# A change to a kernel

A Trainium2 kernel in raw Bass. Each change is traced through the code before it is run; then its result is given, and at the end why.

## The inputs

From the reference program:

~~~python
D_MODEL = 1024
BATCH = 1
SEQ = 256
DEPTH = 2
HEAD_DIM = 64
BRANCH_W = 384
N_BRANCHES = 3
RWKV_HEADS = BRANCH_W // HEAD_DIM
RWKV_W = RWKV_HEADS * HEAD_DIM
DECAY_LORA = 64
AAA_LORA = 64
GATE_LORA = 160
RWKV_GN_EPS = 64e-5
SB_HEADS = BRANCH_W // HEAD_DIM
SB_W = SB_HEADS * HEAD_DIM
MLA_HEADS = 6
MLA_Q_LORA = 256
MLA_KV_LORA = 128
MLA_NOPE_DIM = 64
MLA_ROPE_DIM = 32
MLA_V_DIM = 64
MLA_W = MLA_HEADS * MLA_V_DIM
ROPE_THETA = 10000.0
MAX_POS_OFFSET = 1024
D_FF = 2816
MACARON_WEIGHT = 0.5
Q_BLOCK = 128
NORM_EPS = 1e-6
N_ADA = 9
RWKV_COLS = 3 * RWKV_W + DECAY_LORA + AAA_LORA + GATE_LORA
REST_SPLITS = (SB_W, SB_W, SB_W, MLA_Q_LORA, MLA_KV_LORA, MLA_ROPE_DIM, N_BRANCHES * D_MODEL)
D_IN = RWKV_COLS + 3 * SB_W + MLA_Q_LORA + MLA_KV_LORA + MLA_ROPE_DIM + N_BRANCHES * D_MODEL
kernel_name = 'hybrid_rwkv7_stickbreak_mla_macaron_adaln'
~~~

The reference program's inputs, by name, type and shape:

~~~text
x: float32 [1, 256, 1024]
c: float32 [1, 1024]
positions: int32 [1, 256]
ada_w: float32 [2, 1024, 9216]
ada_b: float32 [2, 9216]
norm_g: float32 [2, 3, 1024]
ffn1_w_in: float32 [2, 1024, 5632]
ffn1_w_out: float32 [2, 2816, 1024]
mix_w_in: float32 [2, 1024, 6080]
rwkv_mu: float32 [2, 1440]
rwkv_w0: float32 [2, 384]
rwkv_w2: float32 [2, 64, 384]
rwkv_a0: float32 [2, 384]
rwkv_a2: float32 [2, 64, 384]
rwkv_g2: float32 [2, 160, 384]
rwkv_k_k: float32 [2, 384]
rwkv_k_a: float32 [2, 384]
rwkv_r_k: float32 [2, 6, 64]
rwkv_lnx_g: float32 [2, 384]
rwkv_lnx_b: float32 [2, 384]
mla_q_norm_g: float32 [2, 256]
mla_w_uq: float32 [2, 256, 576]
mla_kv_norm_g: float32 [2, 128]
mla_w_ukv: float32 [2, 128, 768]
branch_w: float32 [2, 3, 384, 1024]
mix_w_out: float32 [2, 1024, 1024]
ffn2_w_in: float32 [2, 1024, 5632]
ffn2_w_out: float32 [2, 2816, 1024]
final_norm_g: float32 [1024]
~~~

## The kernel

This version passes the check below. Parts that the changes do not touch are left out, as marked.

~~~python
from contextlib import ExitStack
import numpy as np
import concourse.bass as bass
from concourse import mybir
F32 = mybir.dt.float32
F32R = mybir.dt.float32r
I32 = mybir.dt.int32
ALU = mybir.AluOpType
ACT = mybir.ActivationFunctionType
AX_X = mybir.AxisListType.X
P = 128
DEPTH, D, T, F = 2, 1024, 256, 2816
KD, KF, TT = D // P, F // P, T // P
# ... lines 14 to 16 left out
Q_LORA, KV_LORA, ROPE, NOPE = 256, 128, 32, 64
# ... lines 18 to 28 left out
MLA_SCALE = (NOPE + ROPE) ** -0.5
NEG = -1e30
SLOT = 2048
FFN1_IN, FFN1_OUT = 0, 22
ATT_IN, RW_IN, GATE_IN = 33, 40, 46
BRANCH, MIX_OUT = 58, 63
FFN2_IN, FFN2_OUT = 67, 89
# ... lines 36 to 42 left out
SLOT_V, SLOT_KR = 36, 39
# ... lines 44 to 51 left out
V_ADA, V_NORM, V_MU, V_W0, V_A0, V_KK, V_KA, V_RK, V_LG, V_LB, V_QN, V_KVN, V_FN = (
    0, 72, 96, 108, 111, 114, 117, 120, 123, 126, 129, 131, 132)
N_VEC = 140
# ... lines 55 to 59 left out
def shape_constants():
# ... lines 61 to 68 left out
    half = ROPE // 2
# ... lines 70 to 79 left out
        out.append((r // (2 * b) == c // (2 * b)) & (r % (2 * b) < b) & (c % (2 * b) >= b))
# ... lines 81 to 93 stand in the diff
    "u_ready": 4, "gn_sub": 1, "gn_rinv": 1, "ya_final": 1, "ya_lo": 1, "mod_done":
    1, "br_used": 12, "merged": 4, "mg_lo": 4, "hid_ready": 44, "pb_zero": 1, "sb_min": 3, "mla_ke": 3,
# ... lines 96 to 100 left out
    "u_done": 4, "s_done": 3, "y_done": 4, "gn_mean": 1, "gn_stat": 1, "gn_rb": 1,
# ... lines 102 to 110 stand in the diff
Z_BANKS, S_BANK, Y_BANK = (4, 7), 4, 7
# ... lines 112 to 115 left out
def hybrid_trunk(nc, a, per_layer, tally):
    out_dram = a["out"]
    ctx = ExitStack()
    with ctx:
        ctx.enter_context(nc.allow_non_contiguous_dma(reason="vectors and column blocks"))
        def sb(name, shape, dt=F32):
            return ctx.enter_context(nc.sbuf_tensor(name, shape, dt))
# ... lines 123 to 128 left out
        wh = sb("wh", [P, 2, SLOT], F32R)
        wl = sb("wl", [P, 2, SLOT], F32R)
# ... lines 131 to 134 left out
        vec = sb("vec", [P, N_VEC])
        mod = sb("mod", [P, 6 * KD])
        gsc = sb("gsc", [P, 3, KD])
        gatec = sb("gate_cols", [P, 3 * KD])
        gbias = sb("gate_bias", [P, KD])
        phase("h_gap", 64)
        hh = sb("h_hi", [P, KD, T], F32R)
        hl = sb("h_lo", [P, KD, T], F32R)
        scr = sb("scr", [P, KD, T])
        cst = sb("cst", [P, N_CST])
        stat = sb("x_stat", [P, 4])
# ... lines 146 to 153 stand in the diff
        w_uq = w_mla[:, 0:2 * HEADS * P].rearrange("p (k h n) -> p k h n", k=2, h=HEADS)
# ... lines 155 to 163 left out
        onecol = cst[:, C_ONE * P:C_ONE * P + 1]
# ... lines 165 to 171 left out
        def at_(name, cols, dt=F32, off=None):
            if off is not None:
                cur[0] = off
            o = cur[0]
            cur[0] += cols * 4
            assert cur[0] <= room, (name, cur[0], room)
            names[name] = o
            return nc.alloc_sbuf_tensor_at(name, [P, cols], dt, offset=base + o)
        def v3(t, n):
            return t[:, :].rearrange("p (a b) -> p a b", a=n)
        hidh = v3(at_("hid_hi", KF * T, F32R, 0), KF)
# ... lines 183 to 188 stand in the diff
        qk = v3(at_("sb_qk", 6 * T, off=mix0), 6)
# ... lines 190 to 205 left out
        for t, name, off in ((sbz, "sb_z2", names["rw_m"] + 8 * T), (sbe, "sb_e2", names["rw_m"] + 20 * T),
                             (sbs, "sb_s2", names["mla_qT"])):
# ... lines 208 to 222 left out
        def chunks(name, off=None):
# ... lines 224 to 233 left out
        S = scr_all[:, 4 * BW:4 * BW + BW // 2].rearrange("p (c n) -> p c n", c=3)
        pb = scr_all[:, 0:4 * (T + 1)].rearrange("p (r a b) -> p r a b", r=2, a=2)
        lat_sq = scr_all[:, KD * T - 3 * T:KD * T].rearrange("p (a b) -> p a b", a=3)
        late = v3(at_("gates", 16 * T, off=names["rw_tok0"]), 16)
# ... lines 238 to 243 left out
        PS = ctx.enter_context(nc.psum_tensor("PS", [P, 8, 512], F32))
        def out_block(n, c):
# ... lines 246 to 252 stand in the diff
        tally.clear()
        times = [1]
        def sem(name):
            if name not in sems:
                sems[name] = ctx.enter_context(nc.semaphore(name))
            return sems[name]
        def one(name, n=1):
            tally[name] = tally.get(name, 0) + n * times[0]
            return sem(name), n
        def once(name, n=1):
            return sem(name), n
        def at(name, k, l=0):
            v = k + BEFORE.get(name, 0)
            return sem(name), l * per_layer.get(name, 0) + v
        def still(n):
            return 0
        def steps(eng, first, count, peel=0, tail=0):
            if eng is not nc.tensor:
                for s in range(first, first + count):
                    yield s, still
                return
            for s in range(first, first + peel):
                yield s, still
            rounds = (count - peel - tail) // 4
            at0 = first + peel
            times[0] = rounds
            with eng.Fori(0, rounds) as i:
                for u in range(4):
                    yield at0 + u, lambda n: i * n
            times[0] = 1
            for s in range(at0 + 4 * rounds, first + count):
                yield s, still
# ... lines 285 to 296 left out
        def loaded(s, o, l):
            q = s % 4
            per = sum(slot_dmas(v) for v in range(q, SLOTS, 4))
            per_round = slot_dmas(s)
            return sem(f"raw_loaded{q}"), l * (16 * per) + 16 * dmas_before(s) + o(16 * per_round)
# ... lines 302 to 317 left out
            def ada(n, o, l):
                if n >= 4 and not (l == 0 and n in EARLY):
                    sp.wait_ge(*at("ada_used", n - 3 + o(4), l))
                layer, group = ada_place(n, l)
                place, loaded_sem, _ = ada_home(n, l)
                sp.dma_start(place, wada[:, layer * N_ADA * KD + group * 4 + n % 4, :]).then_inc(loaded_sem, 16)
# ... lines 324 to 408 left out
        def _(act):
            def round_half(s, h, o, l):
                n = slot_size(s) // 2
                nc.scalar.activation(wh[:, s % 2, h * n:(h + 1) * n], raw[:, s % 4, h * n:(h + 1) * n],
                                     ACT.Copy).then_inc(*one("w_hi"))
            def round_w(s, o, l):
                act.wait_ge(*loaded(s, o, l))
                act.wait_ge(*at("w_used", s - 1 + o(4), l))
                for h in range(2):
# ... lines 418 to 451 stand in the diff
                    if s < s1 + 9 or (s == s1 + 9 and f == 0):
# ... lines 453 to 461 left out
                .then_inc(sem("c_ready"), 1)
# ... lines 463 to 483 stand in the diff
                                             ACT.Copy)
# ... lines 485 to 492 left out
                    ins.then_inc(*one("att_in"))
# ... lines 494 to 669 left out
                for s in range(BRANCH, FFN2_IN - 1):
# ... lines 671 to 675 left out
                    for i in range(4):
                        if i == 2:
                            round_w(s + 2, still, l)
# ... lines 679 to 690 stand in the diff
            def split_half(s, h, o, l):
                n = slot_size(s) // 2
                dve.wait_ge(*at("w_hi", 2 * s + h + 1 + o(8), l))
                V.tensor_tensor(wl[:, s % 2, h * n:(h + 1) * n], raw[:, s % 4, h * n:(h + 1) * n],
                                wh[:, s % 2, h * n:(h + 1) * n].bitcast(F32), ALU.subtract)\
                    .then_inc(*one("w_split"))
            def split(s, o, l):
                for h in range(2):
                    split_half(s, h, o, l)
# ... lines 700 to 732 stand in the diff
                V.tensor_tensor(gatec[:, cols], adac[:, 48 + n * KD:48 + (n + 1) * KD], bias, ALU.add)
# ... lines 734 to 737 left out
            def ada_bias(n):
                c0 = V_ADA + (3 * n + 2) * KD
# ... lines 740 to 754 stand in the diff
                        split(s + 2, o, l)
                    if 1 <= j <= 8:
                        ada((37, 79)[f] + j, o, l)
            def ada(n, o, l, inc=one):
                q, gr = n % 4, n // 4
                place, loaded_sem, value = ada_home(n, l)
                dve.wait_ge(loaded_sem, value)
                col = ADA_COL.get(gr, 4 * (gr % 16)) + q
                V.scalar_tensor_tensor(place, place, 1.0, crow[:, :], ALU.mult, ALU.mult,
                                       accum_out=adac[:, col:col + 1]).then_inc(*inc("ada_used"))
# ... lines 765 to 773 left out
            def head(l):
                dve.wait_ge(sem("vec_loaded"), 16 * (l + 1))
                V.tensor_scalar(omka[:, :], vec[:, V_KA:V_KA + 3], -1.0, 1.0, ALU.mult, ALU.add)
# ... lines 777 to 782 stand in the diff
            V.memset(gneps[:, :], GN_EPS)
            V.memset(one_b[:, :], 1.0).then_inc(sem("cols_set"), 1)
            dve.wait_ge(sem("c_ready"), 1)
            for n in range(16):
                if n == 10:
                    norm_root(0, 0, once)
# ... lines 789 to 814 stand in the diff
                seen = cst[:, C_SEEN:C_SEEN + 3 * P].unsqueeze(1).broadcast_to([P, 2, 3 * P])
# ... lines 816 to 823 left out
                    V.scalar_tensor_tensor(sbs[c], sbz[c], 0.0, sbe[c], ALU.max, ALU.add).then_inc(*one("sb_sp"))
                def sb_lw(c):
                    dve.wait_ge(*at("sb_summed", c + 1, l))
                    V.tensor_tensor(sbz[c], sbz[c], PS[:, 2 * c:2 * c + 2, 0:384], ALU.subtract).then_inc(*one("sb_lw"))
# ... lines 828 to 839 left out
                dve.wait_ge(sem("rope_ready"), 1)
# ... lines 841 to 1024 left out
                def merge(n, i):
                    dve.wait_ge(*(at("br_done", (0, 4, 7)[n] + i + 1, l) if n == 0 or i < 3 else
                                  at("w_used", BRANCH + (3, 5)[n - 1], l)))
                    ps = PS[:, BR_BANKS[n] + i, :].rearrange("p (a b) -> p a b", a=2)
# ... lines 1029 to 1038 left out
                def merged_lo(i):
                    dve.wait_ge(*at("mg_hi", i + 1, l))
                    V.tensor_tensor(hl[:, 2 * i:2 * i + 2, :], mg[:, 2 * i:2 * i + 2, :],
                                    hh[:, 2 * i:2 * i + 2, :].bitcast(F32), ALU.subtract).then_inc(*one("mg_lo"))
                split(BRANCH + 2, still, l)
                mod_part(l, 44, 48)
                scales(2)
# ... lines 1046 to 1051 stand in the diff
                merge(1, 0)
# ... lines 1053 to 1065 left out
                merged_lo(2)
# ... lines 1067 to 1085 stand in the diff
            G = nc.gpsimd
            def ffn(l, f):
                s0 = FFN1_IN if f == 0 else FFN2_IN
                for s, o in steps(pool, s0, KF):
                    j = s - s0
                    pool.wait_ge(*at("hf_ready", f * KF + j + 1 + o(4), l))
                    dh = hidh[:, bass.ds(o(4) + j, 1), :].rearrange("p a b -> p (a b)")
                    dl = hidl[:, bass.ds(o(4) + j, 1), :].rearrange("p a b -> p (a b)")
                    pool.sem_inc(sem("pool_on"), 1)
                    G.tensor_copy(dh, hf[:, j % 2, :])
# ... lines 1096 to 1106 stand in the diff
                r6 = slice(NOPE, P)
# ... lines 1108 to 1134 left out
                G.tensor_scalar(cosT[r6, :], ang[r6, 1, :], -2.0, 1.0, ALU.mult, ALU.add).then_inc(sem("rope_ready"), 1)
                pool.drain()
            for l in range(DEPTH):
# ... lines 1138 to 1141 left out
                pool.sem_inc(sem("pool_on"), 1)
# ... lines 1143 to 1149 stand in the diff
                    pool.wait_ge(*at("pb_ready", e + 1, l))
                    for i in range(2):
                        c = 10 + i if e == 0 else 2 * e - 2 + i
                        G.tensor_tensor(m[:, c, :], pb[:, e % 2, i, 0:T], pb[:, e % 2, i, 1:T + 1],
                                        ALU.subtract).then_inc(*one("shift_d"))
# ... lines 1155 to 1159 left out
                for b in range(5):
                    for tt in range(TT):
# ... lines 1162 to 1164 left out
                        G.tensor_tensor(X[tt], AT[tt], chunk_mask(LEVELS[b]), ALU.mult).then_inc(*one("X_ready"))
# ... lines 1166 to 1169 left out
        def _(pe):
            M = nc.tensor.matmul
            def mm3(out, wsl, rhs_h, rhs_l, start, stop):
# ... lines 1173 to 1192 stand in the diff
                    w0 = (half * KD + k) * n
                    last = mm3(PS[0:n, b, col:col + T], (s % 2, slice(w0, w0 + n)), hh[:, k, :], hl[:, k, :],
                               k == 0, k == KD - 1)
                return last
            def split_ready(s, half, o, l):
                pe.wait_ge(*at("w_split", 2 * s + half + 1 + o(8), l))
            def out_slot(n, s, first, last_, rows, l, o):
                def product(k, c, start, stop):
                    w0 = k * D + c * P
# ... lines 1202 to 1215 left out
                ins.then_inc(*one("w_used"))
            def tok_mm(out, k, t, wsl):
                ts = slice(t * P, (t + 1) * P)
                w = (slice(None),) + wsl
# ... lines 1220 to 1256 stand in the diff
            for name in ("w_used", "lora_done"):
                pe.sem_inc(sem(name), BEFORE[name])
            pe.wait_ge(sem("id_loaded"), 16)
            pe.wait_ge(sem("c_loaded"), 16)
# ... lines 1261 to 1272 stand in the diff
                        for t in range(TT):
                            col = t if c < 2 else 2 + t
# ... lines 1275 to 1300 stand in the diff
                        r = slice(64 * h, 64 * h + 64)
# ... lines 1302 to 1306 left out
                def sb_sum(c):
                    pe.wait_ge(*at("sb_sp", c + 1, l))
                    for h in range(2):
                        b = 2 * c + h
                        s0, s1 = sbs[c][:, h, 0:T], sbs[c][:, h, T:384]
# ... lines 1312 to 1334 left out
                            in_tile(s + half, 0, 7, half * T).then_inc(*one("w_used"))
# ... lines 1336 to 1338 left out
                    in_tile(s, 1, 7, T).then_inc(*one("w_used"))
# ... lines 1340 to 1614 left out
                for kb in range(9):
# ... lines 1616 to 1622 left out
                    w0 = (kb % 2) * D
                    for c in range(KD):
# ... lines 1625 to 1627 left out
                        if c == KD - 1 and (kb % 2 or kb == 8):
                            ins.then_inc(*one("w_used"))
# ... lines 1630 to 1632 left out
                for i in range(4):
# ... lines 1634 to 1642 stand in the diff
    mu = np.zeros((DEPTH, 12 * P), np.float32)
# ... lines 1644 to 1699 left out
~~~

## The check

Each version is built for the chip and then run in the instruction-level simulator with its race detector on. The run must end, and the outputs must be finite and agree with the reference within bounds. A version can fail by a data race, a semaphore race, a deadlock, NaN or inf, wrong values, a read of memory that it has not written, or a refusal by the build. The simulator fills memory that was never written with NaN and refuses most reads of bytes that still belong to an earlier tile.

## Change 1, to the kernel above

~~~diff
--- before.py
+++ after.py
@@ -81,13 +81,14 @@
     out += [seen, np.zeros((P, P)), seen]
     return np.concatenate([x.astype(np.float32) for x in out], axis=1)
 PER_LAYER = {
-    "w_hi": 200, "hh_ready": 24, "sil_ready": 44, "rt_ready": 3, "rinv_ready": 3, "rb_done": 3,
+    "w_hi": 200, "hh_ready": 8, "sil_ready": 44, "tg_ready": 44, "uh_ready": 24, "ul_ready": 24, "gs_ready": 3,
+    "xd_ready": 24, "xg_ready": 8, "rms_ready": 3, "qk_scaled": 3, "rt_ready": 3, "rinv_ready": 3, "rb_done": 3,
     "att_in": 7, "sb_ln": 3, "pb_ready": 6, "sb_w": 3, "sb_yh": 3, "mla_sq": 1, "mla_rt":
     1, "mla_kv_ready": 2, "mla_qn": 3, "mla_sc": 2, "mla_exp": 2, "mla_p": 6, "mla_yh": 3,
     "lora_in": 1, "kk_sq": 1, "w_gate": 3, "wa_ready": 3, "kk_rt": 1, "e_neg": 1, "e_cum": 1,
     "e_prev": 1, "g_ready": 1, "tok_ready": 4, "z_ready": 10, "wt_ready": 2, "ya_ready": 4, "gn_sq":
-    1, "gn_rt": 1, "ya_hi": 1, "gate_ready": 12, "mg_hi": 4, "w_split": 200, "t_ready": 24,
-    "h_ready": 24, "hf_ready": 44, "ada_used": 72, "x_ready": 24, "sq_ready": 24, "sq_added": 3, "ss_done": 3, "mod_mid": 1, "sb_sp": 3, "sb_lw":
+    1, "gn_rt": 1, "ya_hi": 1, "gate_ready": 12, "mg_hi": 4, "w_split": 200, "t_ready": 8,
+    "h_ready": 8, "hf_ready": 44, "ada_used": 72, "sq_ready": 24, "sq_added": 3, "ss_done": 3, "mod_mid": 1, "sb_sp": 3, "sb_lw":
     3, "sb_yl": 3, "shifted": 12, "mla_rinv": 1, "mla_lat": 3, "mla_qr": 3, "mla_sub": 2, "mla_pr":
     2, "mla_yl": 3, "kk_max": 1, "cum_ready": 1, "kk_rinv": 1, "bon_in": 1, "tilde": 1, "S_ready":
     4, "bon_ready": 1, "a_ready": 10, "T_ready": 12, "tm_ready": 10, "G_ready": 2, "u0_done": 2, "ys_done": 4,
@@ -102,9 +103,21 @@
     "br_done": 10, "sw_ready": 1,
 }
 BEFORE = {"w_split": 7, "w_used": 2, "hf_ready": 4, "hid_ready": 2, "gate_ready": 0, "lora_done": 1, "sq_ready": 8,
-          "sq_added": 1, "ss_done": 1, "rt_ready": 1, "rinv_ready": 1, "rb_done": 1}
+          "sq_added": 1, "ss_done": 1, "rt_ready": 1, "rinv_ready": 1, "rb_done": 1, "rms_ready": 1}
 LAST_BANK = (2, 0, 2)
-SUM_BANK, RMS_BANK = 3, 1
+NORM_BANK = (4, 6, 4, 4)
+BLOCK_DONE = (1, 1, 2, 2, 3, 3, 4)
+UT = T + 2
+UW = T + 64
+def glu_banks(f, j):
+    if j == 2:
+        return (5, 6)
+    if j < 2:
+        return ((0, 1), (2, 3))[(f + j) % 2]
+    return ((2, 3), (0, 1))[j % 2]
+def glu_freed(f, j):
+    return (1 + f, 2)[j - 3] if j < 5 else j - 1
+ATT_BANKS = ((0, 1), (2, 3), (4, 5), 7, 4, 5, 6)
 BR_BANKS = (0, 4, 0)
 ADA_ORDER = {4: 6, 5: 7, 6: 8, 7: 9, 8: 12, 9: 4, 10: 5, 11: 13, 12: 14, 13: 15, 14: 10, 15: 11, 20: 16, 21: 17}
 ADA_COL = {4: 16, 5: 20, 6: 24, 7: 28, 8: 32, 11: 36, 12: 40, 13: 44, 9: 48, 10: 52, 14: 56, 15: 60, 20: 64, 21: 68}
@@ -146,8 +159,9 @@
         omka = sb("omka", [P, 3])
         mla_stat = sb("mla_stat", [P, 2, 12])
         hstat = sb("hstat", [P, 2, 12])
-        cols = sb("small_cols", [P, 6])
-        epsb, gneps, one_b, warm, warm_rt, warm_exp = (cols[:, i:i + 1] for i in range(6))
+        cols = sb("small_cols", [P, 7])
+        epsb, gneps, one_b, warm, warm_rt, warm_exp, warm_silu = (cols[:, i:i + 1] for i in range(7))
+        shift_cols = sb("shift_cols", [P, 4, 2])
         lora = sb("lora", [P, BW])
         lora_g = sb("lora_g", [P, 2, BW])
         w_mla = sb("w_mla", [P, 3 * HEADS * P])
@@ -183,6 +197,12 @@
         hidl = v3(at_("hid_lo", KF * T, F32R), KF)
         sil = v3(at_("sil", 2 * T), 2)
         hf = v3(at_("hf", 2 * T), 2)
+        xg = v3(at_("x_scaled", KD * T, off=names["sil"]), KD)
+        rms = at_("rms", T)[:, :]
+        rms2 = rms.unsqueeze(1).broadcast_to([P, 2, T])
+        tg = at_("glu_in", 4 * T)[:, :].rearrange("p (r h n) -> p r h n", r=2, h=2)
+        uh = v3(at_("u_hi", KD * UW, F32R, 122 * 512), KD)
+        ul = v3(at_("u_lo", KD * UW, F32R), KD)
         yh = v3(at_("y_hi", 9 * T, F32R, 0), 9)
         yl = v3(at_("y_lo", 9 * T, F32R), 9)
         mix0 = cur[0]
@@ -246,7 +266,11 @@
             if c == KD - 1:
                 return PS[:, LAST_BANK[n], 0:T]
             return PS[:, 4 + c // 2, (c % 2) * T:(c % 2 + 1) * T]
-        rms = PS[:, RMS_BANK, 0:T]
+        def rms_row(n):
+            return PS[:, NORM_BANK[n], T:2 * T]
+        def pair(banks, lo, hi):
+            b0, b1 = banks
+            return PS[:, b0:b1 + 1:b1 - b0, lo:hi]
         def bank(b):
             return PS[:, b, :]
         sems = {}
@@ -418,34 +442,64 @@
                     round_half(s, h, o, l)
             def root_table():
                 nc.scalar.activation(warm[:, :], one_b[:, :], ACT.Sqrt)
-            def norm_stats(l, n, inc=one):
+            def x_done(l, n, c):
+                act.wait_ge(*at("xd_ready", KD * (n - 1) + c + 1, l))
+            def squares(l, n, inc=one):
                 for c in range(KD):
                     if n:
-                        act.wait_ge(*at("x_ready", (n - 1) * KD + c + 1, l))
+                        x_done(l, n, c)
                     nc.scalar.activation(scr[:, c, :], x[:, c, :], ACT.Square).then_inc(*inc("sq_ready"))
+            def root(l, n, inc=one):
                 act.wait_ge(*at("ss_done", n, l))
-                nc.scalar.activation(stat[:, 0:2], PS[:, SUM_BANK, 0:2], ACT.Sqrt, scale=1.0 / D,
+                nc.scalar.activation(stat[:, 0:2], PS[:, NORM_BANK[n], 0:2], ACT.Sqrt, scale=1.0 / D,
                                      bias=epsb[:, 0:1]).then_inc(*inc("rt_ready"))
-            def norm(l, n, s):
-                act.wait_ge(*loaded(s, still, l))
-                act.wait_ge(*at("w_used", s - 1, l))
-                round_half(s, 0, still, l)
+            def keep_rms(l, n, inc=one):
+                act.wait_ge(*at("rb_done", n, l))
+                nc.scalar.activation(rms, rms_row(n), ACT.Copy).then_inc(*inc("rms_ready"))
+            def u_shift(l, n):
+                act.wait_ge(*at("gs_ready", n + 1, l))
+                sh = 2 * (n % 3) * KD
+                nc.scalar.activation(uh[:, :, T:UT], mod[:, sh:sh + KD].unsqueeze(2).broadcast_to([P, KD, 2]), ACT.Copy)
+            def u_hi(l, n, c):
+                if n:
+                    x_done(l, n, c)
+                nc.scalar.activation(uh[:, c, 0:T], x[:, c, :], ACT.Copy, scale=gsc[:, n % 3, c:c + 1])\
+                    .then_inc(*one("uh_ready"))
+            def between(l, n, s, ls):
+                act.wait_ge(*at("out_done", 4 * (n - 1) + 1, l))
+                u_shift(l, n)
                 for c in range(KD):
-                    if c == 4:
-                        round_half(s, 1, still, l)
-                    act.wait_ge(*at("t_ready", n * KD + c + 1, l))
-                    sh = 2 * n * KD + c
-                    nc.scalar.activation(hh[:, c, :], scr[:, c, :], ACT.Identity,
-                                         bias=mod[:, sh:sh + 1]).then_inc(*one("hh_ready"))
+                    u_hi(l, n, c)
+                round_w(s + 1, still, ls)
+                squares(l, n)
+            def glu_gate(l, f, j):
+                q = j % 2
+                act.wait_ge(*at("tg_ready", f * KF + j + 1, l))
+                nc.scalar.activation(shift_cols[:, q, :], pair(glu_banks(f, j), T, T + 1).rearrange("p a b -> p (a b)"),
+                                     ACT.Copy)
+                act.drain()
+                act.wait_ge(*at("hf_ready", f * KF + j - 1, l))
+                nc.scalar.activation(sil[:, q, :], tg[:, q, 0, :], ACT.Silu, bias=shift_cols[:, q, 0:1])\
+                    .then_inc(*one("sil_ready"))
             def ffn(l, f):
                 s0, s1 = (FFN1_IN, FFN1_OUT) if f == 0 else (FFN2_IN, FFN2_OUT)
-                for s, o in steps(act, s0, KF):
-                    j = s - s0
-                    round_w(s + 2, o, l)
-                    act.wait_ge(*at("w_used", s + 1 + o(4), l))
-                    act.wait_ge(*at("hf_ready", f * KF + j - 1 + o(4), l))
-                    nc.scalar.activation(sil[:, j % 2, :], PS[:, j % 4, 0:T], ACT.Silu)\
-                        .then_inc(*one("sil_ready"))
+                late = l or f
+                for j in range(KF):
+                    s = s0 + j
+                    act.wait_ge(*loaded(s + 2, still, l))
+                    act.wait_ge(*at("w_used", s + 1, l))
+                    round_half(s + 2, 0, still, l)
+                    if j == 1 and late:
+                        keep_rms(l, 2 * f)
+                    if j > 1 or not late:
+                        glu_gate(l, f, j)
+                    round_half(s + 2, 1, still, l)
+                    if j == 0 and late:
+                        root(l, 2 * f)
+                        nc.scalar.activation(warm_silu[:, :], one_b[:, :], ACT.Silu)
+                    if j == 1 and late:
+                        glu_gate(l, f, 0)
+                        glu_gate(l, f, 1)
                 for s, o in steps(act, s1, 11, peel=1, tail=2):
                     if s == s1 + 9:
                         root_table()
@@ -463,21 +517,49 @@
             act.wait_ge(sem("cols_set"), 1)
             root_table()
             act.wait_ge(sem("x_loaded"), 16)
-            norm_stats(0, 0, inc=once)
+            squares(0, 0, inc=once)
+            root(0, 0, inc=once)
+            keep_rms(0, 0, inc=once)
             round_w(0, still, 0)
+            u_shift(0, 0)
+            for c in range(KD):
+                u_hi(0, 0, c)
+            round_w(1, still, 0)
             for l in range(DEPTH):
-                norm(l, 0, 1)
                 ffn(l, 0)
-                norm_stats(l, 1)
-                norm(l, 1, ATT_IN + 1)
-                for s in range(ATT_IN, RW_IN):
+                between(l, 1, ATT_IN, l)
+                round_w(ATT_IN + 2, still, l)
+                act.wait_ge(sem("rope_ready"), 1)
+                for c in range(KD):
+                    nc.scalar.activation(xg[:, c, :], x[:, c, :], ACT.Copy, scale=gsc[:, 1, c:c + 1])\
+                        .then_inc(*one("xg_ready"))
+                root(l, 1)
+                act.wait_ge(*loaded(SLOT_V, still, l))
+                act.wait_ge(*at("w_used", SLOT_V - 1, l))
+                round_half(SLOT_V, 0, still, l)
+                keep_rms(l, 1)
+                round_half(SLOT_V, 1, still, l)
+                for c in range(KD):
+                    if c == 4:
+                        act.wait_ge(*loaded(SLOT_V + 1, still, l))
+                        act.wait_ge(*at("w_used", SLOT_V, l))
+                    if c in (4, 6):
+                        round_half(SLOT_V + 1, (c - 4) // 2, still, l)
+                    act.wait_ge(*at("t_ready", c + 1, l))
+                    sh = 2 * KD + c
+                    nc.scalar.activation(hh[:, c, :], scr[:, c, :], ACT.Identity,
+                                         bias=mod[:, sh:sh + 1]).then_inc(*one("hh_ready"))
+                for i in range(3):
+                    act.wait_ge(*at("qk_scaled", i + 1, l))
+                    for h in range(2):
+                        v = qk[:, 2 * i + h, :]
+                        ins = nc.scalar.activation(v, v, ACT.Identity, bias=shift_cols[:, i, h:h + 1])
+                    ins.then_inc(*one("att_in"))
+                for s in range(SLOT_V, RW_IN):
                     i = s - ATT_IN
                     act.wait_ge(*at("w_used", s + 1, l))
-                    b = bank(i)
-                    if i < 3:
-                        ins = nc.scalar.activation(qk[:, 2 * i:2 * i + 2, :].rearrange("p a b -> p (a b)"), b,
-                                                   ACT.Copy)
-                    elif s == SLOT_V:
+                    b = bank(ATT_BANKS[i])
+                    if s == SLOT_V:
                         ins = nc.scalar.activation(vs[:, :, 0:256], b.rearrange("p (t n) -> p t n", t=2), ACT.Copy)
                     elif i == 4:
                         nc.scalar.activation(vs[:, :, 256:384], b[:, 0:256].rearrange("p (t n) -> p t n", t=2),
@@ -679,12 +761,13 @@
                         act.wait_ge(*at("merged", i + 1, l))
                         nc.scalar.activation(hh[:, 2 * i:2 * i + 2, :], mg[:, 2 * i:2 * i + 2, :], ACT.Copy)\
                             .then_inc(*one("mg_hi"))
-                norm_stats(l, 2)
-                norm(l, 2, FFN2_IN + 1)
+                between(l, 2, FFN2_IN, l)
                 ffn(l, 1)
                 if l + 1 < DEPTH:
                     round_w(0, still, l + 1)
-                norm_stats(l, 3)
+                    between(l, 3, 0, l + 1)
+            squares(DEPTH - 1, 3)
+            root(DEPTH - 1, 3)
         @block.vector
         def _(dve):
             V = nc.vector
@@ -700,33 +783,44 @@
             def norm_root(l, n, inc=one):
                 dve.wait_ge(*at("rt_ready", n, l))
                 V.reciprocal(stat[:, 2:4], stat[:, 0:2]).then_inc(*inc("rinv_ready"))
-            def norm(l, n):
-                def lo(c):
-                    dve.wait_ge(*at("hh_ready", n * KD + c + 1, l))
-                    sh = 2 * n * KD + c
-                    V.scalar_tensor_tensor(hl[:, c, :], scr[:, c, :], mod[:, sh:sh + 1],
-                                           hh[:, c, :].bitcast(F32), ALU.add, ALU.subtract)\
-                        .then_inc(*one("h_ready"))
-                dve.wait_ge(*at("rb_done", n, l))
-                for c in range(KD + 2):
-                    if c < KD:
-                        V.scalar_tensor_tensor(scr[:, c, :], x[:, c, :], gsc[:, n, c:c + 1], rms,
-                                               ALU.mult, ALU.mult).then_inc(*one("t_ready"))
-                    if c >= 2:
-                        lo(c - 2)
-            def evac_out(l, n, s, ls):
-                if ls < DEPTH:
-                    split_half(s, 0, still, ls)
+            def x_block(l, n, c):
+                dve.wait_ge(*(at("out_done", 4 * (n - 1) + BLOCK_DONE[c], l) if c < KD - 1 else
+                              at("w_used", (FFN1_OUT + 11, MIX_OUT + 4, FFN2_OUT + 11)[n - 1], l)))
+                gc = (n - 1) * KD + c
+                V.scalar_tensor_tensor(x[:, c, :], out_block(n - 1, c), gatec[:, gc:gc + 1], x[:, c, :],
+                                       ALU.mult, ALU.add).then_inc(*one("xd_ready"))
+            def u_lo(l, n, c):
+                dve.wait_ge(*at("uh_ready", n * KD + c + 1, l))
+                if c == 0:
+                    sh = 2 * (n % 3) * KD
+                    V.tensor_tensor(ul[:, :, T:UT], mod[:, sh:sh + KD].unsqueeze(2).broadcast_to([P, KD, 2]),
+                                    uh[:, :, T:UT].bitcast(F32), ALU.subtract)
+                V.scalar_tensor_tensor(ul[:, c, 0:T], x[:, c, :], gsc[:, n % 3, c:c + 1], uh[:, c, 0:T].bitcast(F32),
+                                       ALU.mult, ALU.subtract).then_inc(*one("ul_ready"))
+            def between(l, n, s, ls):
+                split_half(s, 0, still, ls)
+                x_block(l, n, 0)
+                x_block(l, n, 1)
+                split_half(s, 1, still, ls)
+                x_block(l, n, 2)
+                x_block(l, n, 3)
                 for c in range(KD):
-                    if c < KD - 1:
-                        dve.wait_ge(*at("out_done", 4 * n + (1, 1, 2, 2, 3, 3, 4)[c], l))
-                    else:
-                        dve.wait_ge(*at("w_used", (FFN1_OUT + 11, MIX_OUT + 4, FFN2_OUT + 11)[n], l))
-                    gc = n * KD + c
-                    V.scalar_tensor_tensor(x[:, c, :], out_block(n, c), gatec[:, gc:gc + 1], x[:, c, :],
-                                           ALU.mult, ALU.add).then_inc(*one("x_ready"))
-                if ls < DEPTH:
-                    split_half(s, 1, still, ls)
+                    u_lo(l, n, c)
+                    if c < 4:
+                        x_block(l, n, c + 4)
+                split(s + 1, still, ls)
+            def glu_scale(l, f, j):
+                dve.wait_ge(*at("w_used", (FFN1_IN, FFN2_IN)[f] + j + 1, l))
+                if j == 0:
+                    dve.wait_ge(*at("rms_ready", 2 * f, l))
+                if j > 1:
+                    dve.wait_ge(*at("hf_ready", f * KF + j - 1, l))
+                V.tensor_tensor(tg[:, j % 2], pair(glu_banks(f, j), 0, T), rms2, ALU.mult).then_inc(*one("tg_ready"))
+            def glu_out(l, f, j):
+                dve.wait_ge(*at("sil_ready", f * KF + j + 1, l))
+                dve.wait_ge(*at("hid_ready", f * KF + j - 1, l))
+                V.scalar_tensor_tensor(hf[:, j % 2, :], tg[:, j % 2, 1, :], shift_cols[:, j % 2, 1:2], sil[:, j % 2, :],
+                                       ALU.add, ALU.mult).then_inc(*one("hf_ready"))
             def gate_scale(n, bias):
                 dve.drain()
                 cols = slice(n * KD, (n + 1) * KD)
@@ -740,15 +834,25 @@
                 return vec[:, c0:c0 + KD]
             def ffn(l, f):
                 s0, s1 = (FFN1_IN, FFN1_OUT) if f == 0 else (FFN2_IN, FFN2_OUT)
-                for s, o in steps(dve, s0, KF, *((0, 0), (4, 2))[f]):
-                    j = s - s0
-                    split(s + 2, o, l)
-                    dve.wait_ge(*at("sil_ready", f * KF + j + 1 + o(4), l))
-                    dve.wait_ge(*at("hid_ready", f * KF + j - 1 + o(4), l))
-                    V.tensor_tensor(hf[:, j % 2, :], PS[:, j % 4, T:2 * T], sil[:, j % 2, :], ALU.mult)\
-                        .then_inc(*one("hf_ready"))
+                late = l or f
+                for j in range(KF):
+                    s = s0 + j
+                    if j > 1 or not late:
+                        glu_scale(l, f, j)
+                        split_half(s + 2, 0, still, l)
+                        glu_out(l, f, j)
+                        split_half(s + 2, 1, still, l)
+                    else:
+                        split(s + 2, still, l)
+                    if j == 0 and late:
+                        norm_root(l, 2 * f)
+                    if j == 1 and late:
+                        for v in range(2):
+                            glu_scale(l, f, v)
+                        for v in range(2):
+                            glu_out(l, f, v)
                     if f == 0 or 4 <= j < 20:
-                        ada((16, 60)[f] + j, o, l)
+                        ada((16, 60)[f] + j, still, l)
                 for s, o in steps(dve, s1, 11, peel=1, tail=2):
                     j = s - s1
                     if j < 9:
@@ -777,6 +881,7 @@
                 mod_part(l, 0, 16)
                 scales(0)
                 dve.drain()
+                dve.sem_inc(*one("gs_ready"))
             for name in ("w_split", "hf_ready"):
                 dve.sem_inc(sem(name), BEFORE[name])
             V.memset(epsb[:, :], EPS)
@@ -789,26 +894,50 @@
                 if n == 15:
                     split(0, still, 0)
                 ada(n, still, 0, inc=once)
+            head(0)
+            for c in range(KD):
+                u_lo(0, 0, c)
+            split(1, still, 0)
             for l in range(DEPTH):
-                if l:
-                    norm_root(l, 0)
-                else:
-                    head(0)
-                norm(l, 0)
-                split(1, still, l)
                 ffn(l, 0)
                 mod_part(l, 16, 32)
                 scales(1)
                 gate_scale(0, ada_bias(0))
-                evac_out(l, 0, ATT_IN, l)
+                dve.sem_inc(*one("gs_ready"))
+                between(l, 1, ATT_IN, l)
+                def qk_scale(i):
+                    dve.wait_ge(*at("w_used", ATT_IN + i + 1, l))
+                    if i == 0:
+                        dve.wait_ge(*at("rms_ready", 1, l))
+                    V.tensor_copy(shift_cols[:, i, :], pair(ATT_BANKS[i], T, T + 1).rearrange("p a b -> p (a b)"))
+                    V.tensor_tensor(qk[:, 2 * i:2 * i + 2, :], pair(ATT_BANKS[i], 0, T), rms2, ALU.mult)\
+                        .then_inc(*one("qk_scaled"))
+                def h_lo(c):
+                    dve.wait_ge(*at("hh_ready", c + 1, l))
+                    sh = 2 * KD + c
+                    V.scalar_tensor_tensor(hl[:, c, :], scr[:, c, :], mod[:, sh:sh + 1],
+                                           hh[:, c, :].bitcast(F32), ALU.add, ALU.subtract).then_inc(*one("h_ready"))
+                ada(46, still, l)
+                split(ATT_IN + 2, still, l)
                 norm_root(l, 1)
-                norm(l, 1)
-                split(ATT_IN + 1, still, l)
-                ada(46, still, l)
+                split_half(SLOT_V, 0, still, l)
+                qk_scale(0)
+                qk_scale(1)
+                split_half(SLOT_V, 1, still, l)
+                for c in range(4):
+                    h_lo(c)
+                split_half(SLOT_V + 1, 0, still, l)
+                h_lo(4)
+                qk_scale(2)
+                h_lo(5)
+                split_half(SLOT_V + 1, 1, still, l)
+                h_lo(6)
+                h_lo(7)
                 ada(47, still, l)
-                for s in range(ATT_IN, RW_IN - 1):
-                    split(s + 2, still, l)
-                    ada(48 + s - ATT_IN, still, l)
+                for s in range(SLOT_V + 2, RW_IN + 1):
+                    split(s, still, l)
+                    ada(48 + 2 * (s - SLOT_V - 2), still, l)
+                    ada(49 + 2 * (s - SLOT_V - 2), still, l)
                 dve.drain()
                 V.tensor_tensor(mod[:, 32:44], adac[:, 32:44], vec[:, V_ADA + 48:V_ADA + 60], ALU.add)\
                     .then_inc(*one("mod_mid"))
@@ -1046,6 +1175,7 @@
                 V.tensor_copy(gbias[:, :], ada_bias(2))
                 gate_scale(1, ada_bias(1))
                 dve.sem_inc(*one("mod_done"))
+                dve.sem_inc(*one("gs_ready"))
                 for i in range(4):
                     merge(0, i)
                 split(BRANCH + 3, still, l)
@@ -1067,19 +1197,18 @@
                 merged_lo(3)
                 for s in range(MIX_OUT + 2, FFN2_IN):
                     split(s, still, l)
-                evac_out(l, 1, FFN2_IN, l)
-                norm_root(l, 2)
-                norm(l, 2)
-                split(FFN2_IN + 1, still, l)
+                between(l, 2, FFN2_IN, l)
                 ffn(l, 1)
                 gate_scale(2, gbias[:, :])
                 if l + 1 < DEPTH:
                     head(l + 1)
-                evac_out(l, 2, 0, l + 1)
+                    between(l, 3, 0, l + 1)
+            for c in range(KD):
+                x_block(DEPTH - 1, 3, c)
             norm_root(DEPTH - 1, 3)
             dve.wait_ge(*at("rb_done", 3, DEPTH - 1))
             for c in range(KD):
-                V.scalar_tensor_tensor(x[:, c, :], x[:, c, :], vec[:, V_FN + c:V_FN + c + 1], rms, ALU.mult, ALU.mult)\
+                V.scalar_tensor_tensor(x[:, c, :], x[:, c, :], vec[:, V_FN + c:V_FN + c + 1], rms_row(3), ALU.mult, ALU.mult)\
                     .then_inc(sem("out_ready"), 1)
         @block.gpsimd
         def _(pool):
@@ -1096,11 +1225,19 @@
                     pool.drain()
                     G.tensor_tensor(dl, hf[:, j % 2, :], dh.bitcast(F32), ALU.subtract).then_inc(*one("hid_ready"))
             def add_squares(l, n, inc=one):
-                for c in (0, 2):
+                def add(a, b):
+                    return G.tensor_tensor(scr[:, a, :], scr[:, a, :], scr[:, b, :], ALU.add)
+                for c in (0, 2) if n % 3 == 0 and not (n and l + 1 < DEPTH) else (0, 2, 4, 6):
                     pool.wait_ge(*at("sq_ready", (n - 1) * KD + c + 2, l))
-                    G.tensor_tensor(scr[:, c, :], scr[:, c, :], scr[:, c + 1, :], ALU.add)
+                    add(c, c + 1)
                 pool.drain()
-                G.tensor_tensor(scr[:, 0, :], scr[:, 0, :], scr[:, 2, :], ALU.add).then_inc(*inc("sq_added"))
+                if n % 3 == 0 and not (n and l + 1 < DEPTH):
+                    add(0, 2).then_inc(*inc("sq_added"))
+                    return
+                add(0, 2)
+                add(4, 6)
+                pool.drain()
+                add(0, 4).then_inc(*inc("sq_added"))
             pool.sem_inc(sem("hid_ready"), BEFORE["hid_ready"])
             add_squares(0, 0, once)
             def rope():
@@ -1143,7 +1280,11 @@
                 G.tensor_copy(w_uq[:, :, :, 96:112], w_uq[:, :, :, 80:96])
                 G.tensor_copy(w_uq[:, :, :, 112:P], w_uq[:, :, :, 64:80]).then_inc(*one("sw_ready"))
                 add_squares(l, 1)
-                pool.wait_ge(*at("h_ready", 2 * KD, l))
+                pool.wait_ge(*at("rms_ready", 1, l))
+                for c in range(KD):
+                    pool.wait_ge(*at("xg_ready", c + 1, l))
+                    G.tensor_tensor(scr[:, c, :], xg[:, c, :], rms, ALU.mult).then_inc(*one("t_ready"))
+                pool.wait_ge(*at("h_ready", KD, l))
                 pool.sem_inc(sem("pool_on"), 1)
                 G.memset(pb[:, :, :, 0:1], 0.0).then_inc(*one("pb_zero"))
                 def rw_diff(e):
@@ -1173,20 +1314,25 @@
                 M(out, wh[(slice(None),) + wsl], rhs_h, start=start, stop=False, skip_group_check=True)
                 M(out, wh[(slice(None),) + wsl], rhs_l, start=False, stop=False, skip_group_check=True)
                 return M(out, wl[(slice(None),) + wsl], rhs_h, start=False, stop=stop, skip_group_check=True)
-            def first_slot(s, b, h0, l):
+            def u_first(s, banks, n, l):
                 split_ready(s, 1, still, l)
                 for k in range(KD):
-                    pe.wait_ge(*at("hh_ready", h0 + k + 1, l))
+                    pe.wait_ge(*at("uh_ready", n * KD + k + 1, l))
                     for half in range(2):
-                        ps, w0 = PS[:, b, half * T:(half + 1) * T], (half * KD + k) * P
-                        M(ps, wh[:, s % 2, w0:w0 + P], hh[:, k, :], start=(k == 0 and half == 0), stop=False,
-                          skip_group_check=True)
-                        M(ps, wl[:, s % 2, w0:w0 + P], hh[:, k, :], start=False, stop=False, skip_group_check=True)
-                    pe.wait_ge(*at("h_ready", h0 + k + 1, l))
+                        ps, w0 = PS[:, banks[half], 0:UT], (half * KD + k) * P
+                        M(ps, wh[:, s % 2, w0:w0 + P], uh[:, k, 0:UT], start=(k == 0), stop=False, skip_group_check=True)
+                        M(ps, wl[:, s % 2, w0:w0 + P], uh[:, k, 0:UT], start=False, stop=False, skip_group_check=True)
+                    pe.wait_ge(*at("ul_ready", n * KD + k + 1, l))
                     for half in range(2):
-                        ps, w0 = PS[:, b, half * T:(half + 1) * T], (half * KD + k) * P
-                        ins = M(ps, wh[:, s % 2, w0:w0 + P], hl[:, k, :], start=False, stop=(k == KD - 1),
+                        ps, w0 = PS[:, banks[half], 0:UT], (half * KD + k) * P
+                        ins = M(ps, wh[:, s % 2, w0:w0 + P], ul[:, k, 0:UT], start=False, stop=(k == KD - 1),
                                 skip_group_check=True)
+                return ins
+            def u_tile(s, half, b, k0=0, k1=KD):
+                for k in range(k0, k1):
+                    w0 = (half * KD + k) * P
+                    ins = mm3(PS[:, b, 0:UT], (s % 2, slice(w0, w0 + P)), uh[:, k, 0:UT], ul[:, k, 0:UT],
+                              k == 0, k == KD - 1)
                 return ins
             def in_tile(s, half, b, col, n=P):
                 for k in range(KD):
@@ -1220,37 +1366,44 @@
                 M(out, hh[:, k, ts], wh[w], start=(k == 0), stop=False)
                 M(out, hl[:, k, ts], wh[w], start=False, stop=False)
                 return M(out, hh[:, k, ts], wl[w], start=False, stop=(k == KD - 1))
-            def norm(l, n, inc=one):
-                for c in (4, 5, 0, 6, 7):
+            def norm_sums(l, n, pieces, inc=one):
+                for c in pieces:
                     if c == 0:
                         pe.wait_ge(*at("sq_added", n, l))
                     else:
                         pe.wait_ge(*at("sq_ready", (n - 1) * KD + c + 1, l))
                     for t in range(TT):
-                        ins = M(PS[:, SUM_BANK, t:t + 1], scr[:, c, t * P:(t + 1) * P], onecol,
-                                start=(c == 4 and t == 0), stop=(c == KD - 1), skip_group_check=True)
+                        ins = M(PS[:, NORM_BANK[n], t:t + 1], scr[:, c, t * P:(t + 1) * P], onecol,
+                                start=(c == pieces[0] and t == 0), stop=(c == pieces[-1]), skip_group_check=True)
                 ins.then_inc(*inc("ss_done"))
+            def norm_rows(l, n, inc=one):
                 pe.wait_ge(*at("rinv_ready", n, l))
                 for t in range(TT):
-                    ins = nc.tensor.transpose(PS[:, RMS_BANK, t * P:(t + 1) * P],
+                    ins = nc.tensor.transpose(rms_row(n)[:, t * P:(t + 1) * P],
                                               stat[:, 2 + t:3 + t].broadcast_to([P, P]), ident)
                 ins.then_inc(*inc("rb_done"))
             def ffn(l, f):
                 s0, s1 = (FFN1_IN, FFN1_OUT) if f == 0 else (FFN2_IN, FFN2_OUT)
-                for s, o in steps(pe, s0, KF, peel=(2, 6)[f]):
+                for s, o in steps(pe, s0, KF, peel=6):
                     j = s - s0
-                    pe.wait_ge(*at("hf_ready", f * KF + j - 3 + o(4), l))
+                    banks = glu_banks(f, j)
+                    if j > 2:
+                        pe.wait_ge(*at("sil_ready", f * KF + glu_freed(f, j) + o(4), l))
                     if j == 0:
-                        ins = first_slot(s, 0, f * 2 * KD, l)
+                        ins = u_first(s, banks, f * 2, l)
                     for half in range(2) if j else ():
                         split_ready(s, half, o, l)
-                        ins = in_tile(s, half, j % 4, half * T)
+                        ins = u_tile(s, half, banks[half])
+                        if j == 2 and half == 0 and (l or f):
+                            norm_rows(l, 2 * f)
                     ins.then_inc(*one("w_used"))
+                    if j == 1 and (l or f):
+                        norm_sums(l, 2 * f, (0,))
                 for j in range(11):
                     s, o = s1 + j, still
                     pe.wait_ge(*at("hid_ready", f * KF + 2 * j + 2, l))
                     if s == s1:
-                        pe.wait_ge(*at("hid_ready", f * KF + 19, l))
+                        pe.wait_ge(*at("sil_ready", f * KF + 21, l))
                     def moving(k):
                         return hidh[:, 2 * j + k, :], hidl[:, 2 * j + k, :]
                     out_slot(2 * f, s, s == s1, s == s1 + 10, moving, l, o)
@@ -1261,12 +1414,12 @@
             for nh in range(2):
                 ins = M(bank(6 + nh), cst[0:1, P:2 * P], crow[0:1, nh * 512:(nh + 1) * 512], start=True, stop=True)
             ins.then_inc(sem("c_rows"), 1)
-            norm(0, 0, once)
+            norm_sums(0, 0, (4, 5, 0, 6, 7), once)
+            norm_rows(0, 0, once)
             for l in range(DEPTH):
                 ffn(l, 0)
                 if l == 0:
                     pe.wait_ge(sem("cst_loaded"), 16)
-                norm(l, 1)
                 def mla_sum():
                     pe.wait_ge(*at("mla_sq", 1, l))
                     for i, (c, st, sp_) in enumerate(((0, True, False), (1, False, True), (2, True, True))):
@@ -1275,26 +1428,47 @@
                             ins = M(PS[:, 5, col:col + 1], lat_sq[:, c, t * P:(t + 1) * P], onecol,
                                     start=(i == 0 and t == 0), stop=sp_, skip_group_check=True)
                     ins.then_inc(*one("mla_sum"))
-                for s in range(ATT_IN, RW_IN):
-                    i = s - ATT_IN
+                u_first(ATT_IN, ATT_BANKS[0], 1, l).then_inc(*one("w_used"))
+                for half in range(2):
+                    split_ready(ATT_IN + 1, half, still, l)
+                    ins = u_tile(ATT_IN + 1, half, ATT_BANKS[1][half])
+                ins.then_inc(*one("w_used"))
+                norm_sums(l, 1, (0,))
+                split_ready(ATT_IN + 2, 0, still, l)
+                u_tile(ATT_IN + 2, 0, ATT_BANKS[2][0], 0, 4)
+                norm_rows(l, 1)
+                u_tile(ATT_IN + 2, 0, ATT_BANKS[2][0], 4, KD)
+                split_ready(ATT_IN + 2, 1, still, l)
+                u_tile(ATT_IN + 2, 1, ATT_BANKS[2][1]).then_inc(*one("w_used"))
+                for s in range(SLOT_V, RW_IN):
+                    i, b = s - ATT_IN, ATT_BANKS[s - ATT_IN]
                     split_ready(s, 1, still, l)
                     if s == SLOT_V:
+                        for k in range(KD):
+                            wk = (s % 2, slice(k * 256, (k + 1) * 256))
+                            pe.wait_ge(*at("hh_ready", k + 1, l))
+                            for t in range(TT):
+                                ps, ts = PS[:, b, t * 256:(t + 1) * 256], slice(t * P, (t + 1) * P)
+                                M(ps, hh[:, k, ts], wh[(slice(None),) + wk], start=(k == 0 and t == 0), stop=False,
+                                  skip_group_check=True)
+                                M(ps, hh[:, k, ts], wl[(slice(None),) + wk], start=False, stop=False,
+                                  skip_group_check=True)
+                            pe.wait_ge(*at("h_ready", k + 1, l))
+                            for t in range(TT):
+                                ps, ts = PS[:, b, t * 256:(t + 1) * 256], slice(t * P, (t + 1) * P)
+                                ins = M(ps, hl[:, k, ts], wh[(slice(None),) + wk], start=False, stop=(k == KD - 1),
+                                        skip_group_check=True)
+                    elif i == 4:
+                        pe.wait_ge(*at("qk_scaled", 3, l))
                         for t in range(TT):
                             for k in range(KD):
-                                ins = tok_mm(PS[:, i, t * 256:(t + 1) * 256], k, t,
-                                             (s % 2, slice(k * 256, (k + 1) * 256)))
-                    elif i == 4:
-                        for t in range(TT):
-                            for k in range(KD):
-                                tok_mm(PS[:, i, t * P:(t + 1) * P], k, t, (s % 2, slice(k * P, (k + 1) * P)))
-                        ins = in_tile(s, 1, i, T)
-                    elif i == 0:
-                        ins = first_slot(s, i, KD, l)
+                                tok_mm(PS[:, b, t * P:(t + 1) * P], k, t, (s % 2, slice(k * P, (k + 1) * P)))
+                        ins = in_tile(s, 1, b, T)
                     else:
-                        in_tile(s, 0, i, 0)
+                        in_tile(s, 0, b, 0)
                         if i == 6:
                             mla_sum()
-                        ins = in_tile(s, 1, i, T)
+                        ins = in_tile(s, 1, b, T)
                     ins.then_inc(*one("w_used"))
                 def sb_scores(c):
                     for h in range(2):
@@ -1634,9 +1808,9 @@
                     s = MIX_OUT + i
                     pe.wait_ge(*at("mg_lo", i + 1, l))
                     out_slot(1, s, i == 0, i == 3, lambda k: (hh[:, 2 * i + k, :], hl[:, 2 * i + k, :]), l, still)
-                norm(l, 2)
                 ffn(l, 1)
-                norm(l, 3)
+            norm_sums(DEPTH - 1, 3, (4, 5, 0, 6, 7))
+            norm_rows(DEPTH - 1, 3)
 def packed_vectors(a):
     def columns(v):
         return v.reshape(DEPTH, -1, P).transpose(0, 2, 1)
~~~

### Trace

1. Hunks in order.
- PER_LAYER/BEFORE: new counts `uh_ready`, `ul_ready`, `gs_ready`, `xd_ready`, `xg_ready`, `rms_ready`, `qk_scaled`, `tg_ready`; `NORM_BANK`, `glu_banks`, `glu_freed`, `ATT_BANKS`.
- SBUF: `shift_cols`, a seventh small column, and `xg`, `rms`, `tg`, `uh`, `ul` in the overlay.
- ACT: `squares`, `root`, `keep_rms`, `u_shift`, `u_hi`, `between`, `glu_gate`; attention reordered.
- DVE: `x_block`, `u_lo`, `between`, `glu_scale`, `glu_out`, `qk_scale`, `h_lo`; `gs_ready` increments.
- Pool: full-tree `add_squares`, and `t_ready` from `xg` times `rms`.
- PE: `u_first`, `u_tile`, split `norm_sums`/`norm_rows`, new banks.

2. Algebra. `uh+ul` holds x·g in columns 0..255 and the shift in 256 and 257. The product is W(xg) and, in column T, W·shift. `glu_scale` multiplies 0:T by `rms`. `glu_gate` adds shift half 0 before Silu, and `glu_out` adds half 1 and multiplies. Queries and keys get the same through `qk_scale` and the Identity bias. This equals W(xg·rms + shift).

3. Counts. `uh_ready`: layer 0 runs n=0,1,2,3 (32) and layer 1 runs n=1,2 (16), total 48 = 2·24. Layer 1, n=1 waits from 24+8+1=33, the first increment after 32. `xd_ready` is 24 per layer, with the last eight after the layer loop. `gs_ready`: head gives 1, then 2, then 3; head(1) gives 4, which `u_shift(0,3)` wants; layer 1, n=1 wants 5.

4. Does `rms_ready` come out? The `once` gives 1. Then layer 0 n=1 and n=2 give 2 and 3, layer 1 n=0,1,2 give 4, 5, 6. Waits are 3l+n+1, so they match. The tally counts five `one` increments while 2·3 is six, because the last norm uses `rms_row(3)` directly. No printed line compares the tally, and whether a left-out one does stays a residual doubt.

5. GLU banks. f=0: j=0 (0,1), j=1 (2,3), j=2 (5,6), j=3 (0,1), j=4 (2,3). `glu_freed(0,3)`=1, so j=0 is finished; `glu_freed(0,4)`=2. f=1: j=0 (2,3), j=1 (0,1); j=3 waits 2 and j=4 waits 2. From j=5 the count j-1 covers j-2. With peel 6 the other 16 trips make four rounds, and parity survives o(4). `sil_ready` follows ACT's column-T read, itself after `tg_ready`, so both readers are finished. No two engines meet in a bank here.

6. Output and norm banks. `out_block` uses 4..7 plus bank 2, 0, 2. FFN output waits `sil_ready` 21, which frees j=20's (2,3); j=21 sits in (0,1). For n=2 the last block is in bank 0, and j=1 of f=1 writes (0,1) only after `u_first` waited for `ul_ready` 8, which follows `xd` 8. Bank 4 gets `norm_sums` later still. The final norm starts on `sq_ready` for c=4, after DVE read blocks 0 to 3, so bank 4 is free. The Trainium skill's PSUM page makes bank × quadrant the unit to guard, and these waits do that.

7. Attention banks. Slot 33 uses (0,1), 34 (2,3) with old block 7 in bank 2 already read, 35 (4,5), norm bank 6, V bank 7. Slot 37 reuses bank 4 after `qk_scaled` 3. Bank 6 is reused after that too, hence after `keep_rms`. In V, only k=0,t=0 has start; t=1 finds cleared bits and overwrites. Later users of bank 7 and the `sb_scores` waits are partly left out.

8. Can the late FFN start deadlock? ACT j=0: slot s0+2 halves wait for j=0's `w_used`; `root` waits `ss_done`, issued after PE's j=1, whose slot was split in `between`. DVE j=0 splits s0+2 then `norm_root`. PE j=2 does half 0, then `norm_rows` waits for `rinv_ready`: available. ACT j=1: half 0 of s0+3, `keep_rms` on `rb_done`, half 1, then gates 0 and 1. DVE j=1: split s0+3, scales 0 and 1, outs 0 and 1. PE j=3 waits for `sil_ready`, already reachable. At j=2 ACT rounds half 0 before the gate, DVE scales then splits half 0: no cycle. The j=21 trip has the same order.

9. Can attention deadlock? ACT rounds 35 after slot 33 is used; PE sums the norm after slot 34; ACT `root`, DVE `norm_root` after split(35), PE `norm_rows` midway in slot 35. ACT rounds half 36, `keep_rms`, other half. DVE split_half(36,0), `qk_scale(0)`, (1), split_half(36,1), then h_lo 0..3 fed by hh 0..3. At c=4 ACT wants slot 35 used, which PE reaches alone. The half orders of 37 match around h_lo(4) and h_lo(5). `qk_scale(2)` needs slot 35 only. Closed.

10. Is `shift_cols[:, q, :]` overwritten while `glu_out(j-2)` reads it, since ACT waits on `hf_ready` only afterwards? ACT first waits `tg_ready` j+1, and `glu_scale(j)` waited `hf_ready` j-1, the completion of `glu_out(j-2)`. ACT's own bias read has `act.drain()` before it. Closed for j≥2; j=0 and 1 follow a finished phase.

11. Same-engine reads on DVE. `x_block` writes x, `u_lo` reads it, with `uh_ready` between, itself behind `xd_ready`. `gsc` and `mod` precede the drain in `head` or `gate_scale`, which also makes `gs_ready` a completion signal. The Trainium skill's VectorE page says DRAIN per op does not protect such reads; these have semaphores or an explicit drain.

12. Pool and scr. The tree adds 0+1, 2+3, 4+5, 6+7, drains, 0+2 and 4+6, drains, 0+4; PE then uses piece (0,). For n=0 at start and the last n=3, pairs 0..3 go to piece 0 and 4,5,6,7 to PE. The predicate matches. Writing scr with `xg*rms` waits `rms_ready`, after PE's sum read. All operands are in SBUF, legal for GpSimd.

13. Overlay. sil starts at 45056; xg ends 53248, rms 54272, tg 58368; uh 62464 to 72704, ul to 82944. qk at 18432..24576 covers hid, whose readers are finished. xg over sil and hf is written after FFN1. ACT waits `rope_ready` before xg; whether rope scratch touches rms, tg or uh in layer 0 is in left-out lines. Columns 258..319 of uh and ul are never read, since operands stop at UT.

14. Operands. `glu_scale` and `qk_scale` take one PSUM and one SBUF tensor. Moving size 258 fits a bank. ScalarE pointer scale and bias are allowed by its page. `pair` steps by 1 over two banks with equal widths.

15. No printed line gives a fault. The riskiest access is the reuse of banks (0,1) and (2,3) at j=3 and j=4, closed by `pe.wait_ge(*at("sil_ready", f * KF + glu_freed(f, j) + o(4), l))`. Residual doubts are the `rms_ready` tally and overlay neighbours in unseen lines. The forecast is a pass.

Verdict before the run: it passes the check (chance of passing: 71 in 100).

### Result

The version passed the check. It also gave the right result on a Trainium2 chip.

## Why change 1 passed

A near version failed with a data race:

~~~text
RaceCondition: Single-core race (core 0)
WRITE(x_scaled_53) without proper synchronization with prior op READ(ang_109) which is Pool instruction #66, but this WRITE is only synchronized with Pool instructions through #63.
Prior Instruction I-5583 :  PL TensorScalarPtr out=[dt.float32@cosT_set+16384:[[256, 64], [1, 256]]] in=[dt.float32@ang_109_set+65792:[[1024, 64], [1, 256]], -2, 1] op0=AluOpType.mult reverse0=False op1=AluOpType.add reverse1=False apply_transpose=False is_tensor_scalar_addr=False is_scalar_tensor_tensor=False is_tensor_tensor_scan=False negate_second_output=False  update:S[rope_ready]++1
[cut]
~~~

From that version to this one:

~~~diff
--- before.py
+++ after.py
@@ -530,4 +530,5 @@
                 between(l, 1, ATT_IN, l)
                 round_w(ATT_IN + 2, still, l)
+                act.wait_ge(sem("rope_ready"), 1)
                 for c in range(KD):
                     nc.scalar.activation(xg[:, c, :], x[:, c, :], ACT.Copy, scale=gsc[:, 1, c:c + 1])\
~~~

The easiest place to break is the first write of `xg`. The tile is laid with `off=names["sil"]`, and the message shows that this memory is shared with `ang`, the scratch of Pool's rope code. The placement of `ang` itself is in left-out lines.

The last printed read of `ang` is Pool's `G.tensor_scalar(cosT[r6, :], ang[r6, 1, :], -2.0, 1.0, ...)`, which carries `.then_inc(sem("rope_ready"), 1)`. In this version ACT runs `act.wait_ge(sem("rope_ready"), 1)` before the loop that writes `xg`. That increment is on the reading instruction, so the wait orders the read before the overwrite.

The near version differs by that line alone. Its message names the pair: a write of `x_scaled_53` against Pool's read of `ang_109` in I-5583, instruction #66, while the write was ordered only through #63. The printed `update:S[rope_ready]++1` is the increment the added line waits for. DVE's own `dve.wait_ge(sem("rope_ready"), 1)` does not hold back ACT.

The rule, from the message, is that a write into shared bytes must be ordered after the earlier tile's last reader. The kernel also gave the right result on a chip; the near version on a chip is not run.

The trace in hindsight. The forecast was right. Step 13 decided it for the place the near run exposes: it saw that "ACT waits `rope_ready` before xg", but it did not know that `ang` lies there, and it left the rope scratch open for `rms`, `tg` and `uh`. Step 15 then ranked the reuse of banks (0,1) and (2,3) as the riskiest access, so the trace closed the real risk only in passing.

The recounts hold: 48 for `uh_ready`, five `one` increments of `rms_ready`, and the bytes of `xg` to 53248 and `ul` to 82944.

The pass settles the `rms_ready` tally doubt of step 4, and shows no race from rope scratch in this run. Steps 4, 7 and 13 rested partly on left-out lines.

To carry over. When a new tile is laid over an existing overlay region, find the last reader of every earlier tile in those bytes on every engine, including one-off setup such as rope tables, and check that the new writer's engine itself is ordered after that reader, for instance, as here, by waiting for that reader's increment.
